# A change to a kernel

A Trainium2 kernel in raw Bass. Each change is traced through the code before it is run; then its result is given, and at the end why.

## The inputs

From the reference program:

~~~python
D_MODEL = 1024
BATCH = 1
SEQ = 512
DEPTH = 2
HEAD_DIM = 64
Q_BLOCK = 128
ROPE_THETA = 10000.0
NORM_EPS = 1e-6
A_HEADS = 4
A_V_DIM = 2 * HEAD_DIM
B_HEADS = 8
B_PATTERNS = ((128, 1), (512, 4), (2048, 16))
C_HEADS = 4
C_NOPE_DIM = 64
C_ROPE_DIM = 32
C_V_DIM = 128
C_Q_RANK = 384
C_KV_RANK = 256
D_HEADS = 4
D_HEAD_DIM = 128
MIX_WIDTH = A_HEADS * A_V_DIM + B_HEADS * HEAD_DIM
EVEN_WIDTHS = (A_HEADS * 2 * HEAD_DIM, A_HEADS * 2 * HEAD_DIM, A_HEADS * A_V_DIM,
               B_HEADS * HEAD_DIM, B_HEADS * HEAD_DIM, B_HEADS * HEAD_DIM)
ODD_WIDTHS = (C_Q_RANK, C_KV_RANK, C_ROPE_DIM,
              D_HEADS * D_HEAD_DIM, D_HEADS * D_HEAD_DIM, D_HEADS * D_HEAD_DIM)
EVEN_IN = 3072
ODD_IN = 2208
D_FF = 2816
CONV_WIDTH = 3
N_EVEN = (DEPTH + 1) // 2
N_ODD = DEPTH // 2
kernel_name = "hybrid_diff_dilated_mla_stickbreak_trunk"
_drawn_inputs = setup_inputs
def setup_inputs(seed: int = 0) -> dict:
    key = jax.random.key(seed)
    ks = iter(jax.random.split(key, 32))
    def dense(shape, fan_in):
        return jax.random.normal(next(ks), shape, jnp.float32) * (fan_in ** -0.5)
    def gain(shape):
        return 1.0 + 0.02 * jax.random.normal(next(ks), shape, jnp.float32)
    def small(shape, std):
        return std * jax.random.normal(next(ks), shape, jnp.float32)
    return {
        "x": jax.random.normal(next(ks), (BATCH, SEQ, D_MODEL), jnp.float32),
        "mix_norm_g": gain((DEPTH, D_MODEL)),
        "ffn_norm_g": gain((DEPTH, D_MODEL)),
        "final_norm_g": gain((D_MODEL,)),
        "ab_w_in": dense((N_EVEN, D_MODEL, EVEN_IN), D_MODEL),
        "a_lambda_q1": small((N_EVEN, HEAD_DIM), 0.1),
        "a_lambda_k1": small((N_EVEN, HEAD_DIM), 0.1),
        "a_lambda_q2": small((N_EVEN, HEAD_DIM), 0.1),
        "a_lambda_k2": small((N_EVEN, HEAD_DIM), 0.1),
        "a_subln_g": gain((N_EVEN, A_V_DIM)),
        "ab_w_out": dense((N_EVEN, MIX_WIDTH, D_MODEL), MIX_WIDTH),
        "cd_w_in": dense((N_ODD, D_MODEL, ODD_IN), D_MODEL),
        "c_q_norm_g": gain((N_ODD, C_Q_RANK)),
        "c_w_uq": dense((N_ODD, C_Q_RANK, C_HEADS * (C_NOPE_DIM + C_ROPE_DIM)), C_Q_RANK),
        "c_kv_norm_g": gain((N_ODD, C_KV_RANK)),
        "c_w_ukv": dense((N_ODD, C_KV_RANK, C_HEADS * (C_NOPE_DIM + C_V_DIM)), C_KV_RANK),
        "cd_w_out": dense((N_ODD, MIX_WIDTH, D_MODEL), MIX_WIDTH),
        "ffn_w_up": dense((DEPTH, D_MODEL, 2 * D_FF), D_MODEL),
        "ffn_conv_w": dense((DEPTH, CONV_WIDTH, D_FF), CONV_WIDTH),
        "ffn_conv_b": small((DEPTH, D_FF), 0.01),
        "ffn_w_down": dense((DEPTH, D_FF, D_MODEL), D_FF),
    }
def setup_inputs(seed=0):
    import zlib
    import numpy as np
    out = dict(_drawn_inputs(seed))
    spreads = {}
    factors = {'ffn_norm_g': 2.963,
     'final_norm_g': 2.995,
     'a_lambda_q1': 8.0,
     'a_subln_g': 4.072,
     'c_q_norm_g': 8.0,
     'c_kv_norm_g': 8.0,
     'ffn_conv_b': 8.0}
    for name, (base, spread) in spreads.items():
        noise = np.random.default_rng([zlib.crc32(name.encode()), seed]).standard_normal(out[name].shape)
        drawn = base * np.exp(spread * noise) if base else spread * noise
        out[name] = __import__('jax').numpy.asarray(drawn.astype(out[name].dtype))
    for name, factor in factors.items():
        out[name] = (out[name] * factor).astype(out[name].dtype)
    return out
~~~

## The kernel

This version passes the check below. Parts that the changes do not touch are left out, as marked.

~~~python
import math
from contextlib import ExitStack
import concourse.bass as bass
from concourse import mybir
SEQ, DM, DFF = 512, 1024, 2816
NT = SEQ // 128
KT = DM // 128
FT = DFF // 128
UNIT = 2048
LO_COLS = 512
IN_COLS = 4 * 384
EPS = 1e-6
# ... lines 13 to 20 left out
W_C = W_D23 + 2
W_UQ = W_C + 3
W_UKV = W_UQ + 1
W_OUT1 = W_UKV + 1
W_UP1 = W_OUT1 + 4
# ... lines 26 to 30 left out
def trunk_program(nc, x_in, weights, consts, masks, vectors, gains, out):
# ... lines 32 to 35 left out
    with ExitStack() as ctx:
# ... lines 37 to 103 left out
        q_split, k_high, k_low = (nc.alloc_sbuf_tensor_at(n, [128, 2, SEQ], f32r, offset=split_at + 4 * 2 * SEQ * j)
                                  for j, n in enumerate(("q_split", "k_high", "k_low")))
        ps = ctx.enter_context(nc.psum_tensor("ps", [128, 8, 512], f32))
# ... lines 107 to 110 left out
        w_hi_ready, w_lo_ready, mm_done = sem("w_hi_ready"), sem("w_lo_ready"), sem("mm_done")
# ... lines 112 to 128 left out
        act_hi, act_lo = [[sem(f"{n}{l}") for l in range(2)] for n in ("act_hi", "act_lo")]
        half_turned, half_hi, half_lo, early_added = sem("half_turned"), sem("half_hi"), sem("half_lo"), sem("early_added")
        d_k, latent_sum, dv_copied, c_copied, c_squared, c_turned, c_hi, c_lo, q_scaled, kv_scaled, c_roped = (
            sem(n) for n in ("d_k", "latent_sum", "dv_copied", "c_copied", "c_squared", "c_turned", "c_hi", "c_lo",
                             "q_scaled", "kv_scaled", "c_roped"))
        d_q, d_scores, d_soft, d_sp, d_arg, d_exp, d_turned, d_copied, d_pv, d_out = (
            sem(n) for n in ("d_q", "d_scores", "d_soft", "d_sp", "d_arg", "d_exp", "d_turned", "d_copied", "d_pv", "d_out"))
        front_added, front_squared, front_scaled, rstd_ready = (
            sem(n) for n in ("front_added", "front_squared", "front_scaled", "rstd_ready"))
        act_own, dve_own, pool_own = sem("act_own"), sem("dve_own"), sem("pool_own")
        block = ctx.enter_context(nc.Block())
        class Own:
            def __init__(self, eng, steps):
                self.eng, self.steps, self.n, self.shift = eng, steps, 0, 0
            def mark(self, ins):
                ins.then_inc(self.steps, 1)
                self.n += 1
                return self.n
            def wait(self, value):
                self.eng.wait_ge(self.steps, self.shift + value)
            def link(self, ins):
                self.wait(self.mark(ins))
            def loop(self, i, turns, marks):
                start, self.shift = self.n, i * marks
                def end():
                    assert self.n - start == marks, self.n - start
                    self.n, self.shift = start + turns * marks, 0
                return end
        def load_x(eng, t):
            eng.dma_start(x[:, t, :], x_in[0, t * 128:(t + 1) * 128, :]).then_inc(x_loaded[t], 16)
        def norm_base(k):
            return 4 * (k - 1)
        def unit(k):
            return k // 2, k % 2, 128 * (k // 2 + 1)
        X_STEPS, A_FREE, B_FREE = (4, 5, 7, 8), 6, 8
        FIRST_BANK = (6, 7, 2, 3)
        FIRST_TURN = (0, 2, 4, 0)
        BOTH = (0, 1)
        D_PROJECT = {0: (0, 5), 1: (5, 10), 2: (10, 15), 3: (15, 20), 4: (20, 24), 5: (24, 28), 6: (28, 32)}
        D_FILL = {7: (("q", 0, (0,)),), 8: (("q", 1, (0,)),), 9: (("q", 0, (1,)), ("q", 1, (1,))), 10: (("q", 2, BOTH),),
                  11: (("q", 3, BOTH),), 12: (("kv", 0, (0,)), ("kv", 1, (0,))), 13: (("kv", 0, (1,)), ("kv", 1, (1,))),
                  14: (("kv", 2, BOTH),), 15: (("kv", 3, BOTH),)}
        C_BANK = (0, 1, 4, 5, 2)
        UQ_BANK = (0, 1, 4, 5)
        UKV_BANK = (2, 6, 0, 4)
        O_BANK = (2, 3, 0, 1)
        def latents_ending(n):
            return [(kind, t) for kind, t, parts in D_FILL.get(n, ()) if 1 in parts]
        def d_unit(n):
            p, (i, m, w) = n // 8, unit(n % 8)
            return (p, i, m, w) if p == 0 else (p, 3 - i, m, 128 * (4 - i))
# ... lines 180 to 186 stand in the diff
        OUT_FILL = {0: 1, 2: 2, 3: 3, 4: 4, 5: 5, 7: 6}
        OUT_ADD = {0: 0, 1: 1, 3: 2, 4: 3, 5: 4, 6: 5, 8: 6}
        @block.sync
        def _(sp):
            def load(m, slot, used=UNIT):
                sp.dma_start(w_raw[:, slot, 0:used], weights[m, :, 0:used]).then_inc(w_loaded[slot], 16)
            sp.dma_start(cst[:, 0:C_CMUL], consts[:, 0:C_CMUL]).then_inc(ident_loaded, 16)
            sp.dma_start(w_raw[:, 0, 0:768], weights[0, :, 0:768]).then_inc(first_loaded, 16)
            sp.dma_start(w_raw[:, 0, 768:IN_COLS], weights[0, :, 768:IN_COLS]).then_inc(w_loaded[0], 16)
            load_x(sp, 1)
            load_x(sp, 2)
            load(1, 1, IN_COLS)
            load_x(sp, 3)
            sp.dma_start(cst[:, C_CMUL:], consts[:, C_CMUL:]).then_inc(cst_loaded, 16)
            sp.dma_start(vec[:, :], vectors).then_inc(vec_loaded, 16)
            sp.dma_start(masks_f32, masks).then_inc(mask_loaded, 16)
            with sp.Fori(1, n_tiles // 2) as j:
                for slot in range(2):
                    sp.wait_ge(w_lo_ready, 2 * j + slot - 1)
                    sp.dma_start(w_raw[:, slot, :].unsqueeze(1),
                                 weights[ds(2 * j + slot, 1), :, :].rearrange("m p n -> p m n"))\
                      .then_inc(w_loaded[slot], 16)
            if n_tiles % 2:
                sp.wait_ge(w_lo_ready, n_tiles - 2)
                load(n_tiles - 1, (n_tiles - 1) % 2)
            for t in range(NT):
                sp.wait_ge(front_scaled, t + 1)
                sp.wait_ge(src_ready, 4 * NT + t + 1)
                sp.dma_start(out[0, t * 128:(t + 1) * 128, :], final[:, t, :]).then_inc(out_stored, 16)
            sp.wait_ge(out_stored, 16 * NT)
        @block.gpsimd
        def _(pool):
            own = Own(pool, pool_own)
            def split_lo(m, slot, used=UNIT, step=LO_COLS):
                pool.wait_ge(w_hi_ready, m + 1)
                for c in range(0, used, step):
                    cols = slice(c, c + step)
                    ins = pool.tensor_tensor(w_lo[:, slot, cols], w_raw[:, slot, cols],
                                             w_hi[:, slot, cols].bitcast(f32), ALU.subtract)
                ins.then_inc(w_lo_ready, 1)
            def split_range(a, b):
                b = min(b, n_tiles)
                if a >= b:
                    return
                if a % 2:
                    split_lo(a, 1)
                    a += 1
                if b - a >= 2:
                    with pool.Fori(0, (b - a) // 2) as j:
                        for slot in range(2):
                            split_lo(2 * j + (a + slot), slot)
                if (b - a) % 2:
                    split_lo(b - 1, 0)
            def rope_tile(g, t):
                pool.wait_ge(part_sum, 4 * g + (t + 1))
                src = y[:, t, ds(384 * g, 256)].rearrange("p (m d) -> p m d", m=4)
                t1, t2 = (tmp[:, j, 256 * (t % 2):256 * (t % 2) + 256].rearrange("p (m d) -> p m d", m=4) for j in range(2))
                cos, sin = (tab[:, t, :].unsqueeze(1).broadcast_to([128, 4, 64]) for tab in (cos64, sin64))
                own.mark(pool.tensor_tensor(t1, src, cos, ALU.mult))
                own.mark(pool.tensor_tensor(t2[:, :, 0:32], src[:, :, 32:64], sin[:, :, 0:32], ALU.mult))
                own.link(pool.tensor_tensor(t2[:, :, 32:64], src[:, :, 0:32], sin[:, :, 32:64], ALU.mult))
                q_dst, k_dst = stage_q(t), stage_k(t)
                pool.tensor_tensor(q_dst, t1[:, 0:2, :], t2[:, 0:2, :], ALU.add).then_inc(rope_ready, 1)
                k1, k2 = (tt[:, 2:4, :].unsqueeze(2).broadcast_to([128, 2, 2, 64]) for tt in (t1, t2))
                pool.tensor_tensor(k_dst, k1, k2, ALU.add).then_inc(rope_ready, 1)
            pool.wait_ge(cst_loaded, 16)
            for t in range(2):
                rope_tile(0, t)
            with pool.Fori(1, 8) as g:
                end = own.loop(g - 1, 7, 12)
                pool.wait_ge(qk_turned, 3 * g)
                for t in range(NT):
                    pool.wait_ge(rope_ready, 8 * g + 2 * t - 2)
                    rope_tile(g, t)
                end()
# ... lines 262 to 268 stand in the diff
            t1 = c_tmp[:, 0, 0:128].rearrange("p (t d) -> p t d", t=NT).unsqueeze(2)
            t2 = c_tmp[:, 1, 0:128].rearrange("p (t d) -> p t d", t=NT).unsqueeze(2)
            c4, s4 = cos32.unsqueeze(2), sin32.unsqueeze(2)
            own.mark(pool.tensor_tensor(t1, kr4, c4, ALU.mult))
            own.mark(pool.tensor_tensor(t2[:, :, :, 0:16], kr4[:, :, :, 16:], s4[:, :, :, 0:16], ALU.mult))
            own.link(pool.tensor_tensor(t2[:, :, :, 16:], kr4[:, :, :, 0:16], s4[:, :, :, 16:], ALU.mult))
            own.link(pool.tensor_tensor(kr4, t1, t2, ALU.add))
            k4 = k_tok.rearrange("p t (h d) -> p t h d", h=4)
            pool.tensor_copy(k4[:, :, :, 64:96], kr4.broadcast_to([128, NT, 4, 32])).then_inc(c_roped, 1)
            for t in range(NT):
                pool.wait_ge(q_scaled, t + 1)
                q4 = q_tok[:, t, :].rearrange("p (h d) -> p h d", h=4)[:, :, 64:96]
                t1, t2 = (c_tmp[:, j, 128 * t:128 * t + 128].rearrange("p (h d) -> p h d", h=4) for j in range(2))
                c4, s4 = (tab[:, t, :].unsqueeze(1).broadcast_to([128, 4, 32]) for tab in (cos32, sin32))
                own.mark(pool.tensor_tensor(t1, q4, c4, ALU.mult))
                own.mark(pool.tensor_tensor(t2[:, :, 0:16], q4[:, :, 16:], s4[:, :, 0:16], ALU.mult))
                own.link(pool.tensor_tensor(t2[:, :, 16:], q4[:, :, 0:16], s4[:, :, 16:], ALU.mult))
                ins = pool.tensor_tensor(q4, t1, t2, ALU.add)
            ins.then_inc(c_roped, 1)
            split_range(W_OUT1, n_tiles)
        @block.scalar
        def _(sc):
            own = Own(sc, act_own)
            def split_hi(slot, fill, used=UNIT):
                sc.wait_ge(w_loaded[slot], 16 * fill)
                sc.activation(w_hi[:, slot, 0:used], w_raw[:, slot, 0:used], ACT.Copy).then_inc(w_hi_ready, 1)
            def split_piece(m, a, b, last):
                sc.wait_ge(w_loaded[m % 2], 16 * (m // 2 + 1))
                ins = sc.activation(w_hi[:, m % 2, a:b], w_raw[:, m % 2, a:b], ACT.Copy)
                if last:
                    ins.then_inc(w_hi_ready, 1)
            def split_after(n):
                if n + 2 < n_tiles:
                    sc.wait_ge(mm_done, 4 * (n + 1))
                    split_hi(n % 2, n // 2 + 2)
            def split_after_in_loop(i, n0):
                sc.wait_ge(mm_done, 8 * i + 4 * (n0 + 1))
                split_hi(n0 % 2, i + (n0 // 2 + 2))
            gains_asked = [0]
            def load_gain():
                g = gains_asked[0]
                sc.dma_start(gain[:, :], gains[:, g, :]).then_inc(gain_loaded, 16)
                gains_asked[0] += 1
            roots = [0]
            def root(a, b):
                sc.wait_ge(var_ready, roots[0] + 1)
                roots[0] += 1
                sc.activation(sd[:, a:b], var[:, a:b], ACT.Sqrt).then_inc(sd_ready, 1)
            def inverse_root(a, b):
                sc.wait_ge(var_ready, roots[0] + 1)
                roots[0] += 1
                own.link(sc.activation(sd[:, a:b], var[:, a:b], ACT.Ln))
# ... lines 321 to 363 left out
            def late_half(l):
                n0, place = (W_OUT1, 0) if l else (W_OUT0, 4)
# ... lines 366 to 465 left out
            def attention_c(h, g):
# ... lines 467 to 470 left out
                for k in range(9):
                    if k < 8:
                        exp_unit("C", g, k)
                    if EARLY_FILL[g].get(k - 1) == 3:
                        split_after(W_OUT1)
# ... lines 476 to 596 left out
            def turned_high(c):
                sc.wait_ge(c_turned, c + 1)
                sc.activation(hT_hi[:, c, :], ps[:, C_BANK[c], :], ACT.Copy, scale=vec[:, V_CG + c:V_CG + c + 1])\
                  .then_inc(c_hi, 1)
            for n in range(17):
# ... lines 602 to 634 left out
                if n == 15:
                    sc.wait_ge(mm_done, 4 * (W_C + 2))
                    split_piece(W_UQ, 0, 1152, True)
# ... lines 638 to 641 left out
            split_piece(W_UKV, 0, 1536, True)
# ... lines 643 to 645 left out
            split_after(W_UQ)
            for t in range(NT):
                half_high(8 + t + 1, O_BANK[t], 4, t)
            split_after(W_UKV)
# ... lines 650 to 653 left out
            norm(3, W_OUT1 + 2)
# ... lines 655 to 676 left out
        def _(ve):
# ... lines 678 to 701 left out
            def split_lo(m, slot, used=UNIT):
                ve.wait_ge(w_hi_ready, m + 1)
                ve.tensor_tensor(w_lo[:, slot, 0:used], w_raw[:, slot, 0:used], w_hi[:, slot, 0:used].bitcast(f32),
                                 ALU.subtract).then_inc(w_lo_ready, 1)
# ... lines 706 to 719 left out
            def scale_x(k, t, dst):
                if dst is xn and t >= 2:
                    ve.wait_ge(turned, 8 * turns[0] + 2 * (t - 1))
                ve.scalar_tensor_tensor(xn[:, t % 2, :] if dst is xn else dst[:, t, :], x[:, t, :],
# ... lines 724 to 784 left out
            def late_half(l):
                for t in range(NT):
                    if t == 3:
                        add_early(W_OUT1 if l else W_OUT0, 7)
# ... lines 789 to 829 left out
            def attention_a(g):
                split_lo(2 * g + 3, 1, IN_COLS)
# ... lines 832 to 834 left out
                split_lo(2 * g + 4, 0, IN_COLS)
# ... lines 836 to 853 left out
            def attention_b(g, more, between={}):
                for k in range(9):
# ... lines 856 to 872 left out
                    if k == 1:
                        split_lo(2 * g + 3, 1, IN_COLS if more else UNIT)
                    if k == 5 and more:
                        split_lo(2 * g + 4, 0, UNIT if more == "last" else IN_COLS)
# ... lines 877 to 885 left out
            def attention_c(h, g):
                for s in range(2):
                    ve.wait_ge(qk_turned, 24 + 4 * (g - 8) + 2 * s + 2)
                    ve.tensor_copy(qk[0:96, 2 + s, :], ps[0:96, 5 + 2 * s, :]).then_inc(kT_ready, 1)
                    if s == 0:
                        add_early(W_OUT1, 4 * (g - 8), 2)
                for k in range(11):
# ... lines 893 to 896 left out
                    f = EARLY_FILL[g].get(k)
                    if f is not None:
                        add_early(W_OUT1, f)
# ... lines 900 to 974 left out
            first_part_low(slice(768, IN_COLS), w_lo_ready)
# ... lines 976 to 981 left out
            split_lo(1, 1, IN_COLS)
# ... lines 983 to 997 left out
            split_lo(2, 0, IN_COLS)
# ... lines 999 to 1023 left out
            with ve.Fori(0, 4) as g:
                end = own.loop(g, 4, 12)
                attention_a(g)
                end()
            variance(0, 16, 1.0 / 128)
            def sub_norm(t, h):
                o = y[:, t, 384 * h:384 * h + 128]
                ins = ve.scalar_tensor_tensor(o, o, rstd[:, 4 * t + h:4 * t + h + 1], sub_gain[:, :], ALU.mult, ALU.mult)
                if h == 3:
                    ins.then_inc(src_ready, 1)
            def sub_norms(first, steps):
                return {k: lambda n=first + j: sub_norm(n // 4, n % 4) for j, k in enumerate(steps)}
            between = {4: {3: lambda: refine(0, 16), **sub_norms(0, range(4, 9))}, 5: sub_norms(5, range(9)),
                       6: sub_norms(14, range(2))}
            for g, more in ((4, "first"), (5, "next"), (6, "last"), (7, "")):
                attention_b(g, more, between.get(g, {}))
            late_half(0)
            norm(1, W_OUT0 + 2)
            mlp(0, W_UP0)
            norm(2, W_DQK - 2)
            def d_key(h):
                ve.wait_ge(mm_done, 4 * ((W_DQK, W_DQK + 1, W_D23, W_D23 + 1)[h]) + 4)
                ve.tensor_copy(dk[:, h, :], ps[:, (1, 3, 5, 5)[h], :]).then_inc(d_k, 1)
            for h in range(2):
                d_key(h)
            for t in range(NT):
                ve.wait_ge(mm_done, 4 * (W_DV + 1) + t + 1)
                ve.tensor_copy(dv[:, t, :], ps[:, 4 + t, :]).then_inc(dv_copied, 1)
            def copy_latent(what):
                j, t, a, b = c_fill(what)
                ve.wait_ge(latent_sum, j + 1)
                ve.tensor_copy(c_tok[:, t, a:b], ps[:, 4 + j % 2, 0:b - a]).then_inc(c_copied, 1)
            def copy_turned(n):
                p, i, m, w = d_unit(n)
                ve.wait_ge(d_turned, n + 1)
                if n >= 2:
                    ve.wait_ge(d_pv, n - 1)
                ve.tensor_copy(probsT[:, m, 0:w], ps[:, 2 + m, 0:w]).then_inc(d_copied, 1)
            def copy_out(n):
                p, i, m, w = d_unit(n)
                ve.wait_ge(d_pv, n + 2)
                ve.tensor_copy(o_D[:, i, 256 * p:256 * p + 256], ps[:, 6 + n // 2 % 2, 0:256]).then_inc(d_out, 1)
            def turned_low(c):
                ve.wait_ge(c_hi, c + 1)
                ve.scalar_tensor_tensor(hT_lo[:, c, :], ps[:, C_BANK[c], :], vec[:, V_CG + c:V_CG + c + 1],
                                        hT_hi[:, c, :].bitcast(f32), ALU.mult, ALU.subtract).then_inc(c_lo, 1)
            for n in range(16):
                p, i, m, w = d_unit(n)
                ve.wait_ge(d_soft, n + 1)
                sp_ = d_sums[:, m, 0:w]
                ve.scalar_tensor_tensor(sp_, ps[:, m, 0:w], 0.0, tmp[:, m, 0:w], ALU.max, ALU.add).then_inc(d_sp, 1)
# ... lines 1075 to 1082 stand in the diff
                    copy_turned(n - 2)
                if n >= 5 and n % 2:
                    copy_out(n - 5)
                if n == 12:
                    ve.wait_ge(c_squared, 4)
# ... lines 1088 to 1094 stand in the diff
            copy_turned(15)
            copy_out(12)
            ve.wait_ge(c_squared, 8)
            variance(4, 8, 1.0 / 256)
            for c in range(3, 5):
                turned_low(c)
            copy_out(14)
            for t in range(NT):
                ve.wait_ge(mm_done, 4 * (W_C + 2) + 2 * t + 2)
                ve.tensor_scalar(q_tok[:, t, :], ps[:, UQ_BANK[t], 0:384], rstd[:, t:t + 1], None, ALU.mult)\
                  .then_inc(q_scaled, 1)
                if t == 0:
                    refine(4, 8)
            for t in range(NT):
                ve.wait_ge(mm_done, 4 * W_UKV + t + 1)
                kv = ps[:, UKV_BANK[t]:UKV_BANK[t] + 2, 0:384].rearrange("p c (h d) -> p c h d", h=2)
                ve.tensor_scalar(k_tok[:, t, :].rearrange("p (c h d) -> p c h d", c=2, h=2)[:, :, :, 0:64],
                                 kv[:, :, :, 0:64], rstd[:, 4 + t:5 + t], None, ALU.mult)
                ve.tensor_scalar(v_tok[:, t, :].rearrange("p (c h d) -> p c h d", c=2, h=2),
                                 kv[:, :, :, 64:192], rstd[:, 4 + t:5 + t], None, ALU.mult).then_inc(kv_scaled, 1)
            for t in range(NT):
                half_low(8 + t + 1, O_BANK[t], 4, t)
            for g in (8, 9):
                attention_c(g - 8, g)
            late_half(1)
            norm(3, W_OUT1 + 2)
            mlp(1, W_UP1)
            ve.wait_ge(gain_loaded, 16 * 4)
            for t in range(NT):
                ve.wait_ge(front_added, t + 1)
                own.mark(ve.tensor_tensor(final[:, t, 0:512], x[:, t, 0:512], gain[:, 0:512], ALU.mult))
            ve.wait_ge(front_squared, 4)
            own.link(ve.tensor_scalar(var[:, 4:8], ss[:, 4:8], 1.0 / DM, EPS, ALU.mult, ALU.add))
            def scale_back(t):
                ve.scalar_tensor_tensor(final[:, t, 512:1024], x[:, t, 512:1024], rstd[:, t:t + 1], gain[:, 512:1024],
                                        ALU.mult, ALU.mult).then_inc(src_ready, 1)
            for t in range(NT):
                add_to_x(W_ALL - 2, t)
                if t >= 1:
                    scale_back(t - 1)
                at = slice(t, t + 1)
                ve.wait_ge(ss_ready, 4 * 4 + t + 1)
                ve.scalar_tensor_tensor(var[:, at], ss[:, at], 1.0 / DM, var[:, 4 + t:5 + t], ALU.mult, ALU.add)\
                  .then_inc(var_ready, 1)
                roots[0] += 1
                ve.wait_ge(sd_ready, roots[0])
                own.link(ve.reciprocal(rstd[:, at], sd[:, at]))
                own.link(ve.tensor_tensor(rs_a[:, at], rstd[:, at], rstd[:, at], ALU.mult))
                own.link(ve.scalar_tensor_tensor(rs_a[:, at], rs_a[:, at], -0.5, var[:, at], ALU.mult, ALU.mult))
                ve.scalar_tensor_tensor(rstd[:, at], rs_a[:, at], 1.5, rstd[:, at], ALU.add, ALU.mult)\
                  .then_inc(rstd_ready, 1)
# ... lines 1146 to 1148 left out
        def _(pe):
            PASSES = ((hT_hi, w_hi), (hT_hi, w_lo), (hT_lo, w_hi))
# ... lines 1151 to 1153 left out
            def turn_tile(t, source, ready, bank=None):
                bank = 2 * t if bank is None else bank
# ... lines 1156 to 1171 left out
            def last_two(n, a_part, b_part, b_ready=None, a_bank=4, a_ready=None):
                for step in ("A0", "A1", "A2", "B0", "B1", "A3", "x0", "B2", "x1", "B3"):
# ... lines 1174 to 1182 left out
                    if step == "A0":
                        pe.wait_ge(w_lo_ready, n + 1)
# ... lines 1185 to 1189 left out
                    for k, m in products:
                        if step == "B0" and (k, m) == (0, 1):
                            pe.wait_ge(w_lo_ready, n + 2)
                        h, w = PASSES[m]
# ... lines 1194 to 1200 left out
            def first_tile(tile):
                slot = tile % 2
                pe.wait_ge(w_hi_ready, tile + 1)
                for half, s in ((0, 0), (0, 1), (1, 0), (1, 1)):
# ... lines 1205 to 1212 left out
                    for k, m in products:
                        if half == 0 and s == 0 and (k, m) == (0, 1):
                            pe.wait_ge(w_lo_ready, tile + 1)
# ... lines 1216 to 1219 left out
                        h, w = PASSES[m]
# ... lines 1221 to 1230 left out
            def tokens_tile(slot, first, last, k0, nk, width, banks, before=None, offset=0, inc=1):
                for t in range(NT):
                    if before:
                        before(t)
                    for k in range(nk):
                        for n, (h, w) in enumerate(PASSES):
# ... lines 1237 to 1241 left out
            def channels(slot, s, bank, pitch=256):
                for k in range(KT):
                    for n, (h, w) in enumerate(PASSES):
# ... lines 1245 to 1270 left out
            def early_product(l, n0, place, f, bank=None):
                c, t = f // 4, f % 4
                if t == 0:
                    pe.wait_ge(w_lo_ready, n0 + c + 1)
                if l == 0:
                    pe.wait_ge(half_lo, 3 if f == 0 else 4)
                else:
                    pe.wait_ge(half_lo, 8 + min(f + 1, 4))
                if f >= 2 and bank is None:
                    pe.wait_ge(early_added, 8 * l + f - 1)
                for k in range(4):
                    for m, (h_, w_) in enumerate(PASSES):
                        ins = pe.matmul(ps[:, bank or 4 + f % 2, :], h_[:, place + k, t * 128:(t + 1) * 128],
                                        w_[:, (n0 + c) % 2, k * 512:(k + 1) * 512], start=k == 0 and m == 0,
                                        stop=k == 3 and m == 2)
                ins.then_inc(mm_done, 1)
            def project_late(l):
                n0, place, last_group = (W_OUT1, 0, 9) if l else (W_OUT0, 4, 7)
                for t in range(NT):
                    if t == 3:
                        early_product(l, n0, 0 if l == 0 else 4, 7)
# ... lines 1292 to 1296 left out
            def turn_qk(g, at_once=False, tiles=range(NT)):
                for t in tiles:
                    pe.wait_ge(rope_ready, 8 * g + (8 if at_once else 2 * t + 2))
                    for j, bank in enumerate((2, 0, 1)):
# ... lines 1301 to 1303 left out
            def part_product(g, u, bank, passes, first, last):
                half, t = u // 4, u % 4
                for k in range(4):
                    for n in passes:
                        h_, w_ = PASSES[n]
# ... lines 1309 to 1313 left out
            def part(g, u):
                if u % 4 == 0:
                    pe.wait_ge(w_lo_ready, 2 * g + (u // 4 + 1))
# ... lines 1317 to 1389 left out
                part(g + 1, 6)
                turn_pair(g, 1)
                scores("A", g, 5)
                part(g + 1, 7)
                pair_values(g, 1)
                scores("A", g, 6)
                scores("A", g, 7)
                turn_pair(g, 2)
                part(g + 2, 0)
                pair_values(g, 2)
                pe.wait_ge(exp_ready, 8 * g + 8)
                turn_qk(g + 1)
                turn_pair(g, 3)
                part(g + 2, 1)
                pair_values(g, 3)
            def attention_b(g, more):
                for k in range(10):
                    if k < 8:
                        scores("B", g, k)
                    if k == 9 and more:
                        turn_qk(g + 1)
                    if more and k in NEXT_PART:
                        part(g + 1, NEXT_PART[k])
                    if more == "last" and k == 7:
                        early_turn(0, 0)
                        early_turn(0, 1)
                    elif more and k == 7:
                        part(g + 2, PART_AFTER[k])
                    if not more and k in OUT_FILL:
                        early_product(0, W_OUT0, 0, OUT_FILL[k])
                    if 1 <= k <= 8:
                        turn_probs("B", g, k - 1)
                    if k >= 2:
                        values("B", g, k - 2)
                    if more == "last" and k == 8:
                        early_turn(0, 2)
                        early_turn(0, 3)
                if more == "last":
                    early_product(0, W_OUT0, 0, 0)
                elif more:
                    part(g + 2, PART_AFTER[9])
            def turn_heads(g, s):
                h = g - 8
                if g == 9:
                    if s == 0:
                        pe.wait_ge(early_added, 8 + 4)
                    else:
                        pe.wait_ge(o_ready, 4 * g)
                for src, bank in ((q_tok, 4 + 2 * s), (k_tok, 5 + 2 * s)):
                    for t in range(NT):
                        ins = pe.transpose(ps[0:96, bank, t * 128:(t + 1) * 128],
                                           src[:, t, (2 * h + s) * 96:(2 * h + s + 1) * 96], ident)
# ... lines 1442 to 1447 stand in the diff
                        pe.wait_ge(kT_ready, 2 * (g - 8) + m + 1)
                        if k >= 2:
                            pe.wait_ge(exp_ready, 8 * g + k - 1)
                        elif g == 8:
                            pe.wait_ge(half_lo, 8 + 3 + k)
                        pe.matmul(ps[:, m, 0:w], qk[0:96, m, i * 128:(i + 1) * 128], qk[0:96, 2 + m, 0:w],
                                  start=True, stop=False)
                        pe.matmul(ps[:, m, w - 128:w], ident_bf[:, :], mask_bf[:, M_CAUSAL:M_CAUSAL + 128],
# ... lines 1456 to 1463 stand in the diff
                    if k >= 2:
                        values("C", g, k - 2)
                if g == 8:
                    early_product(1, W_OUT1, 4, 4, 2)
                    turn_heads(9, 1)
            def mlp(l, n0):
                def pair(i, first=False):
                    for half in range(2):
                        if first and half == 0:
                            first_tile(n0)
                            continue
                        pe.wait_ge(w_lo_ready, 2 * i + (n0 + half + 1))
                        for s in range(2):
                            if half:
                                pe.wait_ge(val_bank_free[l], 2 * i + s + 1)
                            channels(half, s, ps[:, 2 * half + s:2 * half + s + 1, :])
                    pe.wait_ge(conv_done[l], 2 * i + 2)
                pair(0, first=True)
                with pe.Fori(1, FT // 2) as i:
                    pair(i)
                n1 = n0 + FT
                def down_tile(slot, parts, last, wait_w, wait_lo, beside=False):
                    pe.wait_ge(w_lo_ready, wait_w)
                    pe.wait_ge(act_lo[l], wait_lo)
                    for c, units, first, stop, incs in parts:
                        for t in range(NT):
                            if beside and t == 2:
                                pe.wait_ge(val_bank_free[l], 2 + FT)
                            for u in units:
                                for n, (h, w) in enumerate(PASSES):
                                    if beside:
                                        a = first_lo[:, u, :] if n == 2 else first_hi[:, u, :]
                                    else:
                                        a = h[:, 4 * slot + u, :]
                                    ins = pe.matmul(ps[:, 4 * c + t, :], a[:, t * 128:(t + 1) * 128],
                                                    w[:, slot, u * 512:(u + 1) * 512],
                                                    start=first and u == units[0] and n == 0,
                                                    stop=stop and u == units[-1] and n == 2)
                            if incs[t]:
                                ins.then_inc(mm_done, incs[t])
                every, four = (1, 1, 1, 1), (0, 1, 2, 3)
                down_tile(0, [(0, four, True, False, every)], False, n1 + 1, 4, beside=True)
                with pe.Fori(0, 2) as i:
                    for b in range(2):
                        down_tile(1 - b, [(0, four, False, False, every)], False,
                                  2 * i + (n1 + b + 2), 8 * i + 4 * (b + 2))
                down_tile(1, [(0, (0, 1), False, True, (0, 0, 0, 2)), (1, (2, 3), True, False, (0, 0, 0, 2))],
                          False, n1 + 6, 24)
                for j in (6, 7, 8):
                    down_tile(j % 2, [(1, four, False, False, every)], False, n1 + j + 1, 4 * (j + 1))
                pe.wait_ge(act_lo[l], 40)
# ... lines 1515 to 1520 left out
            def group_0(t, half, passes=(0, 1, 2), units=range(4), inc=0):
                for n in passes:
                    pe.wait_ge(turn_lo if n == 2 else turn_hi, 2 * t + half + 1)
                    h_, w_ = PASSES[n]
# ... lines 1525 to 1548 left out
            pe.wait_ge(w_lo_ready, 1)
# ... lines 1550 to 1558 left out
            pe.wait_ge(w_lo_ready, 2)
# ... lines 1560 to 1566 left out
            pe.wait_ge(w_lo_ready, 3)
# ... lines 1568 to 1573 left out
            for g, more in ((4, "first"), (5, "next"), (6, "last"), (7, "")):
                attention_b(g, more)
            project_late(0)
            mlp(0, W_UP0)
            first_tile(W_DQK)
            pe.wait_ge(w_lo_ready, W_DQK + 2)
            for s in range(2):
                channels((W_DQK + 1) % 2, s, ps[:, 2 + s:3 + s, :])
            for half in range(2):
                pe.wait_ge(w_lo_ready, W_DV + half + 1)
                tokens_tile((W_DV + half) % 2, half == 0, half == 1, 4 * half, 4, 512, range(4, 8))
            def d_project(a, b):
                for step in range(a, b):
                    block, k = step // 8, step % 8
                    tile = W_D23 + block // 2
                    if k == 0:
                        if block % 2 == 0:
                            pe.wait_ge(w_lo_ready, tile + 1)
                        pe.wait_ge((dv_copied, dv_copied, d_q, d_k)[block], (1, 2, 3, 3)[block])
                    col = 256 * k + 128 * (block % 2)
                    for n, (h, w) in enumerate(PASSES):
                        ins = pe.matmul(ps[:, 4 + block % 2:5 + block % 2, :], w[:, tile % 2, col:col + 128], h[:, k:k + 1, :],
                                        start=k == 0 and n == 0, stop=k == KT - 1 and n == 2)
                    if k == KT - 1:
                        ins.then_inc(mm_done, 2)
            def latent(what, parts):
                j, t, a, b = c_fill(what)
                width, n = b - a, W_C + (j >= 4)
                cut = 5 if j < 4 else 3
                for part in parts:
                    if t == 0:
                        pe.wait_ge(w_lo_ready, n + part + 1)
                    if part == 0 and j >= 2:
                        pe.wait_ge(c_copied, j - 1)
                    if part == 0 and j < 2:
                        pe.wait_ge((d_q, d_k)[j], 4)
                    for k in ((range(cut), range(cut, KT))[part]):
                        col = width * (k - cut * part) + (3 * 384 if j >= 4 and part == 0 else 0)
                        for m, (h, w) in enumerate(PASSES):
                            ins = pe.matmul(ps[:, 4 + j % 2, 0:width], h[:, k, t * 128:(t + 1) * 128],
                                            w[:, (n + part) % 2, col:col + width],
                                            start=k == 0 and m == 0, stop=k == KT - 1 and m == 2)
                    ins.then_inc((mm_done, latent_sum)[part], 1)
            def turn_latent(c):
                pe.wait_ge(c_copied, (4, 4, 7, 8, 8)[c])
                if c == 4:
                    pe.wait_ge(d_copied, 15)
                elif c < 2:
                    pe.wait_ge(d_arg, 15 + c)
                for t in range(NT):
                    ins = pe.transpose(ps[:, C_BANK[c], t * 128:(t + 1) * 128], c_tok[:, t, c * 128:(c + 1) * 128], ident)
# ... lines 1625 to 1636 stand in the diff
                ins.then_inc(mm_done, 2)
            def up_kv(t):
                if t == 0:
                    pe.wait_ge(w_lo_ready, W_UKV + 1)
                    pe.wait_ge(c_lo, 5)
                    pe.wait_ge(d_copied, 16)
                elif t == 1:
                    pe.wait_ge(d_out, 8)
                else:
                    pe.wait_ge(q_scaled, (2, 4)[t - 2])
                for c in range(2):
                    for k in range(2):
                        for m, (h, w) in enumerate(PASSES):
                            ins = pe.matmul(ps[:, UKV_BANK[t] + c, 0:384], h[:, 3 + k, t * 128:(t + 1) * 128],
                                            w[:, W_UKV % 2, k * 768 + 384 * c:k * 768 + 384 * c + 384],
                                            start=k == 0 and m == 0, stop=k == 1 and m == 2)
                ins.then_inc(mm_done, 1)
            def d_turn(n):
                p, i, m, w = d_unit(n)
                pe.wait_ge(d_exp, n + 1)
                if n >= 2:
                    pe.wait_ge(d_copied, n - 1)
                for b in range(i + 1):
                    ins = pe.transpose(ps[:, 2 + m, b * 128:(b + 1) * 128], probs[:, m, b * 128:(b + 1) * 128], ident)
                ins.then_inc(d_turned, 1)
            def d_values(n):
                p, i, m, w = d_unit(n)
                if n == 0:
                    pe.wait_ge(dv_copied, NT)
                pe.wait_ge(d_copied, n + 1)
                if m == 0 and n >= 4:
                    pe.wait_ge(d_out, (n - 2) // 2)
                for b in range(i + 1):
                    ins = pe.matmul(ps[:, 6 + n // 2 % 2, 128 * m:128 * m + 128], probsT[:, m, b * 128:(b + 1) * 128],
                                    dv[:, b, 256 * p + 128 * m:256 * p + 128 * m + 128], start=b == 0, stop=b == i)
                ins.then_inc(d_pv, 1)
            for n in range(16):
                p, i, m, w = d_unit(n)
                if n % 8 < 2:
                    pe.wait_ge(d_q, 2 * p + m + 1)
                    pe.wait_ge(d_k, 2 * p + m + 1)
                if n >= 2:
                    pe.wait_ge(d_arg, n - 1)
                pe.matmul(ps[:, m, 0:w], qk[:, 2 * p + m, i * 128:(i + 1) * 128], dk[:, 2 * p + m, 0:w],
                          start=True, stop=False)
                pe.matmul(ps[:, m, w - 128:w], ident_bf[:, :], mask_bf[:, M_STRICT:M_STRICT + 128],
                          start=False, stop=True).then_inc(d_scores, 1)
                if n in D_PROJECT:
                    d_project(*D_PROJECT[n])
                for kind, t, parts in D_FILL.get(n, ()):
                    latent((kind, t), parts)
# ... lines 1688 to 1711 left out
            early_product(1, W_OUT1, 4, 0, 2)
# ... lines 1713 to 1808 left out
~~~

## The check

Each version is built for the chip and then run in the instruction-level simulator with its race detector on. The run must end, and the outputs must be finite and agree with the reference within bounds. A version can fail by a data race, a semaphore race, a deadlock, NaN or inf, wrong values, a read of memory that it has not written, or a refusal by the build. The simulator fills memory that was never written with NaN and refuses most reads of bytes that still belong to an earlier tile.

## Change 1, to the kernel above

~~~diff
--- before.py
+++ after.py
@@ -180,7 +180,7 @@
         def c_fill(what):
             kind, t = what
             return (t, t, 0, 384) if kind == "q" else (4 + t, t, 384, 672)
-        EARLY_FILL = {8: {2: 1, 4: 2, 7: 3}, 9: {3: 5, 6: 6}}
+        EARLY_FILL = {8: {1: 1, 2: 2, 7: 3}, 9: {1: 5, 7: 6}}
         NEXT_PART = {0: 2, 2: 3, 3: 4, 4: 5, 5: 6, 6: 7}
         PART_AFTER = {7: 0, 9: 1}
         MIX_BANK = (2, 3, 3, 3)
@@ -262,7 +262,7 @@
             pool.wait_ge(w_lo_ready, W_OUT0 + 2)
             split_range(W_OUT0 + 2, W_C + 2)
             split_lo(W_C + 2, (W_C + 2) % 2, 1440, 480)
-            pool.wait_ge(w_lo_ready, W_UKV)
+            split_lo(W_UQ, W_UQ % 2, 1152, 384)
             split_lo(W_UKV, W_UKV % 2, 1536)
             pool.wait_ge(c_copied, 8)
             kr4 = kr.unsqueeze(2)
@@ -1075,8 +1075,8 @@
                 ve.wait_ge(d_sp, n + 1)
                 own.link(ve.tensor_tensor_scan(sp_[:, ::-1], sp_[:, ::-1], sp_[:, ::-1], 0.0, ALU.add, ALU.max))
                 ve.tensor_tensor(sp_, ps[:, m, 0:w], sp_, ALU.subtract).then_inc(d_arg, 1)
-                if n in (4, 7):
-                    d_key(2 + n // 7)
+                if n in (3, 6):
+                    d_key(1 + n // 3)
                 for what in latents_ending(n):
                     copy_latent(what)
                 if n >= 2:
@@ -1088,7 +1088,6 @@
                     variance(0, 4, 1.0 / 384)
                 if n == 14:
                     refine(0, 4)
-            split_lo(W_UQ, W_UQ % 2, 1152)
             copy_turned(14)
             for c in range(3):
                 turned_low(c)
@@ -1442,6 +1441,9 @@
                     ins.then_inc(qk_turned, 1)
             def attention_c(h, g):
                 for k in range(10):
+                    f = EARLY_FILL[g].get(k)
+                    if k == 1:
+                        early_product(1, W_OUT1, 4, f)
                     if k < 8:
                         i, m, w = unit(k)
                         pe.wait_ge(qT_ready, 2 * (g - 8) + m + 1)
@@ -1456,8 +1458,7 @@
                                   start=False, stop=True).then_inc(scores_ready, 1)
                     if k == 9 and g == 8:
                         turn_heads(9, 0)
-                    f = EARLY_FILL[g].get(k)
-                    if f is not None:
+                    if f is not None and k > 1:
                         early_product(1, W_OUT1, 4, f)
                     if 1 <= k <= 8:
                         turn_probs("C", g, k - 1)
@@ -1625,12 +1626,16 @@
                 ins.then_inc(c_turned, 1)
             def up_q(t):
                 if t == 0:
-                    pe.wait_ge(w_lo_ready, W_UQ + 1)
-                    pe.wait_ge(c_lo, 3)
+                    pe.wait_ge(c_hi, 3)
+                    pe.wait_ge(c_lo, 1)
                 if t == 3:
                     pe.wait_ge(c_lo, 4)
-                for k in range(3):
-                    for m, (h, w) in enumerate(PASSES):
+                for m, (h, w) in enumerate(PASSES):
+                    if t == 0 and m == 1:
+                        pe.wait_ge(w_lo_ready, W_UQ + 1)
+                    if t == 0 and m == 2:
+                        pe.wait_ge(c_lo, 3)
+                    for k in range(3):
                         ins = pe.matmul(ps[:, UQ_BANK[t], 0:384], h[:, k, t * 128:(t + 1) * 128],
                                         w[:, W_UQ % 2, k * 384:k * 384 + 384],
                                         start=k == 0 and m == 0, stop=k == 2 and m == 2)
~~~

### Trace

1. The diff, hunk by hunk.
- `EARLY_FILL`: fills 1, 2, 5, 6 move to k = 1, 2, 1, 7. PE and DVE use all of them; ACT uses only value 3.
- Pool: `wait_ge(w_lo_ready, W_UKV)` becomes `split_lo(W_UQ, ..., 1152, 384)`, which touches w_raw, w_hi, w_lo and w_lo_ready.
- DVE: `d_key(2)` and `d_key(3)` move from n = 4, 7 to n = 3, 6 (bank 5, dk, d_k).
- DVE: its `split_lo(W_UQ)` goes, with its wait on w_hi_ready.
- PE `attention_c`: the fill at k = 1 comes before the scores, the others stay after them (banks 4 and 5).
- PE `up_q`: passes become the outer loop, and the t = 0 waits change (banks 0, 1, 4, 5).

2. Fills: which banks? `bank or 4 + f % 2` gives f = 1, 3, 5 bank 5 and f = 2, 6 bank 4. Fills 0 and 4 use bank 2.
The earlier owner of banks 4 and 5 is `turn_heads(g, 0)`, with q in 4 and k in 5. At k = 0 (m = 0) PE waits `qT_ready` and `kT_ready` at `2 * (g - 8) + 1`.
DVE's bank 5 copy `ps[0:96, 5 + 2 * s, :]` with s = 0 carries that kT_ready count. So bank 5 is free when f = 1 or f = 5 starts ahead of scores 1. The bank 4 reader is not printed, but the qT_ready wait is unchanged and precedes both bank 4 fills.

3. Fill waits, g = 8. f = 1 needs half_lo 10, and scores 0 already took 11. f = 2 at k = 2 needs half_lo 11 and early_added 9, which is the add of fill 0 in the s = 0 part of DVE's `attention_c`.
f = 3 at k = 7 needs early_added 10, the add of f = 1 that emptied bank 5. `turn_heads(9, 0)` waits 12, so fills 0 to 3 are added before banks 4 and 5 are rewritten.
For g = 9, f = 5 needs 12, f = 6 needs 13 (f = 4, added at s = 0), and f = 7 in `project_late` needs 14 (f = 5). All counts follow the DVE add order 0..7.

4. Does the early fill skip an order that kT_ready 2 or 4 gave? DVE reads fill 0 or 4 from bank 2 between its two kT copies, and PE learns of that through scores 1. The moved product writes bank 5 only; `turn_probs` still comes after scores 1.
w_lo is waited at t = 0 of each c: f = 0 and f = 4, both earlier in program order.

5. Could DVE and PE block each other at the fills? DVE adds f = 1 in its k = 1; PE makes it right after scores 0, before `turn_probs(0)`. DVE adds f = 2 in its k = 2; PE makes it before `turn_probs(1)` and needs early_added 9, already given. The unseen DVE lines in that loop body precede the add, but nothing PE does up to f = 2 is newly dependent on a later DVE turn.
ACT still finds value 3 at k - 1 = 7, with `split_after(W_OUT1)` waiting for all four first products.

6. Pool split of W_UQ. Columns 0, 384, 768 cover 1152 exactly, and the last instruction increments. `w_hi_ready >= W_UQ + 1` comes from ACT after `mm_done >= 4 * (W_C + 2)`.
Does that protect w_lo from readers of tile W_C + 1 in the same slot? Latent part 0 of kv t = 3 supplies the last of those counts, and all q second parts come before it on PE. Yes. Operands have the same kind and memory as the other Pool splits.

7. The removed Pool wait also ordered W_UKV's w_lo write after DVE's loop, hence after the reads of W_C + 2. The new gate is `w_hi_ready >= W_UKV + 1`. ACT's own `split_piece(W_UKV, ...)` overwrites w_hi in that slot, which the same latent matmuls read, so ACT must already be behind them; the lines just before it are left out.
w_lo_ready now rises for W_C + 2, W_UQ and W_UKV from one queue, so the counts cannot be met out of order.

8. The removed DVE split took a wait on w_hi_ready. What follows has its own: `copy_turned(14)` waits d_turned 15 and d_pv 13, and `turned_low(c)` waits c_hi c + 1, which passes through ACT and `c_turned`. ACT writes hT_hi[c] over data read by the same matmul groups as hT_lo[c], so c_hi carries that order too.

9. `d_key`: n = 3 gives 1 + 1 = 2 and n = 6 gives 3, once each. Head 2 waits mm_done `4 * W_D23 + 4`, the end of block 1 at step 15, the first step of PE's n = 3 piece (15, 20). Step 16 then waits d_q 3, after that increment.
Could PE need DVE's later n = 3 work, `copy_turned(1)`, before step 15? DVE's n = 3 starts with d_soft 4, which follows scores 3, so PE's earlier turns cannot depend on it without hanging the old version.
Head 3 waits for step 31, in PE's n = 6. Step 24 waits d_k 3 at n = 5, now given at n = 3. Bank 5 stays ordered; the q latent t = 1 at n = 8 still waits d_k 4.

10. `up_q`: start is (m, k) = (0, 0) and stop is (2, 2), so the first and last matmul hold the flags and the nine-term sum is unchanged.
Bank 0 was C_BANK[0]: c_lo 1 ends DVE's read, c_hi 3 ends ACT's. Bank 1 (t = 1) and bank 4 (t = 2) need c_lo 2 and 3; t = 0 already waited 3 in pass 2. Bank 5 has c_lo 4. hT_hi 0..2 come under c_hi 3, hT_lo under c_lo 3, w_lo under W_UQ + 1 before pass 1.

11. Is w_hi of W_UQ written before pass 0? The w_lo_ready wait that implied it now comes after pass 0. One remaining carrier is c_hi 3 from ACT, if `turned_high(2)` follows `split_piece(W_UQ, 0, 1152, True)`. ACT is strict FIFO by the Trainium skill's TensorE page.
The calls of `turned_high` are left out. Printed evidence: c = 1 needs d_arg 16, from DVE's last turn, while the split is in ACT's n == 15; omitted lines sit between it and the W_UKV split, where such calls fit. c_hi 3 is a new wait that would serve this order. No printed line shows the opposite.

12. Downstream: `split_after(W_UQ)` overwrites w_hi only after mm_done `4 * (W_UQ + 1)`, and PE took w_lo_ready W_UQ + 1 before that, so Pool's reads are over. SP reloads the raw slot on the same count.

13. Weighing: no certain fault appears. The riskiest access is PE's pass 0 read of w_hi for W_UQ, closed by `pe.wait_ge(c_hi, 3)` provided ACT's order is as inferred. If nothing orders it, a data race would be met first. The forecast is a pass.

Verdict before the run: it passes the check (chance of passing: 80 in 100).

### Result

The version passed the check.

## Why change 1 passed

A near version failed with a data race:

~~~text
PsumBankConflict: PSUM bank conflict (core 0): PE WRITE(ps) and the earlier DVE READ(ps) both use PSUM bank 0, partitions 0-31, and nothing orders them: the earlier instruction is DVE instruction #635 and engine PE is only synchronized with DVE instructions through #634.
[cut]
~~~

From that version to this one:

~~~diff
--- before.py
+++ after.py
@@ -1628,4 +1628,5 @@
                 if t == 0:
                     pe.wait_ge(c_hi, 3)
+                    pe.wait_ge(c_lo, 1)
                 if t == 3:
                     pe.wait_ge(c_lo, 4)
~~~

The near version breaks at PSUM bank 0. `turn_latent(0)` fills `C_BANK[0]`, which is 0; ACT reads it in `turned_high(0)` and DVE in `turned_low(0)`. `up_q(0)` then writes `UQ_BANK[0]`, also 0.

In the kernel before the change, `pe.wait_ge(c_lo, 3)` stood ahead of every matmul of `up_q(0)`, so DVE's read was over. The change moves that wait down to the third pass and starts the first pass under `pe.wait_ge(c_hi, 3)`. That count comes from ACT and says nothing of DVE's read. `pe.wait_ge(c_lo, 1)` puts it back, since `turned_low(0)` makes the first increment of `c_lo`.

The near version lacks only this line. Its message has PE writing bank 0 against DVE instruction #635, with PE synchronized only through #634. The pair is likely the first `up_q(0)` matmul and `turned_low(0)`; the message names neither.

Banks 1 and 4 need counts 2 and 3, which the moved wait gives before t = 1; bank 5 has `pe.wait_ge(c_lo, 4)`. The deciding rule is the Trainium skill's PSUM page: order accesses by bank and quadrant. The message applies it. The near version on a chip: not run.

The trace in hindsight. The forecast was right. Step 10 decided it: "c_lo 1 ends DVE's read, c_hi 3 ends ACT's" is the bank 0 order whose loss the near version shows. The recount agrees: `early_added` waits 9, 10, 12, 13 and 14 for fills 2, 3, 5, 6 and 7; `half_lo` 10 and 11; steps 15, 24 and 31 of `d_project`; nine matmuls per `up_q` sum.

Step 11 rested on left-out lines for the place of `turned_high`, and step 7 on the unseen lines before ACT's `W_UKV` split. The pass shows no race reported there, but not which line orders them. Step 13 ranked the `w_hi` read above bank 0.

To carry over. When a wait is moved later inside a group of matmuls, list everything it ordered: besides the operand it names, it may have been what kept another engine's read of the output's PSUM bank ahead of the first write.
